# A change to a kernel

A Trainium2 kernel in raw Bass. Each change is traced through the code before it is run; then its result is given, and at the end why.

## The inputs

From the reference program:

~~~python
D_MODEL = 2048
BATCH = 1
SEQ = 512
DEPTH = 1
HEAD_DIM = 64
N_Q_HEADS = 16
N_KV_HEADS = 4
Q_PER_KV = N_Q_HEADS // N_KV_HEADS
ATTN_WIDTH = N_Q_HEADS * HEAD_DIM
KV_WIDTH = N_KV_HEADS * HEAD_DIM
WINDOW = 128
BLOCK = 128
ROPE_THETA = 500000.0
ROT_DIM = HEAD_DIM // 4
CONV_WIDTH = D_MODEL // 2
CONV_K = 3
N_MEM = 256
X_HEADS = 4
X_HEAD_DIM = 128
X_WIDTH = X_HEADS * X_HEAD_DIM
D_FF = -(-8 * D_MODEL // (3 * 256)) * 256
IN_SIZES = (ATTN_WIDTH, KV_WIDTH, KV_WIDTH, CONV_WIDTH, CONV_WIDTH, CONV_WIDTH, D_MODEL, D_MODEL)
IN_WIDTH = sum(IN_SIZES)
EPS = 1e-6
kernel_name = "hybrid_swa_sink_shortconv_gated_merge"
_drawn_inputs = setup_inputs
def setup_inputs(seed: int = 0) -> dict:
    key = jax.random.key(seed)
    ks = jax.random.split(key, 20)
    f32 = jnp.float32
    def nrm(k, shape, scale):
        return jax.random.normal(k, shape, f32) * scale
    L, D = DEPTH, D_MODEL
    return {
        "x": nrm(ks[0], (BATCH, SEQ, D), 1.0),
        "mem": nrm(ks[1], (BATCH, N_MEM, D), 1.0),
        "g_mix": 1.0 + nrm(ks[2], (L, D), 0.02),
        "w_in": nrm(ks[3], (L, D, IN_WIDTH), D ** -0.5),
        "conv_w": nrm(ks[4], (L, CONV_K, CONV_WIDTH), CONV_K ** -0.5),
        "sinks": nrm(ks[5], (L, N_Q_HEADS), 0.5),
        "w_attn_o": nrm(ks[6], (L, ATTN_WIDTH, D), ATTN_WIDTH ** -0.5),
        "w_conv_o": nrm(ks[7], (L, CONV_WIDTH, D), CONV_WIDTH ** -0.5),
        "w_out": nrm(ks[8], (L, D, D), D ** -0.5),
        "g_xattn": 1.0 + nrm(ks[9], (L, D), 0.02),
        "g_mem": 1.0 + nrm(ks[10], (L, D), 0.02),
        "w_xq": nrm(ks[11], (L, D, X_WIDTH), D ** -0.5),
        "w_xkv": nrm(ks[12], (L, D, 2 * X_WIDTH), D ** -0.5),
        "w_xo": nrm(ks[13], (L, X_WIDTH, D), X_WIDTH ** -0.5),
        "g_ffn": 1.0 + nrm(ks[14], (L, D), 0.02),
        "w_gate_up": nrm(ks[15], (L, D, 2 * D_FF), D ** -0.5),
        "w_down": nrm(ks[16], (L, D_FF, D), D_FF ** -0.5),
        "g_final": 1.0 + nrm(ks[17], (D,), 0.02),
    }
def setup_inputs(seed=0):
    import zlib
    import numpy as np
    out = dict(_drawn_inputs(seed))
    spreads = {}
    factors = {'g_mix': 2.914,
     'sinks': 64.0,
     'g_xattn': 8.0,
     'g_mem': 8.0,
     'g_ffn': 14.119,
     'g_final': 7.987}
    for name, (base, spread) in spreads.items():
        noise = np.random.default_rng([zlib.crc32(name.encode()), seed]).standard_normal(out[name].shape)
        drawn = base * np.exp(spread * noise) if base else spread * noise
        out[name] = __import__('jax').numpy.asarray(drawn.astype(out[name].dtype))
    for name, factor in factors.items():
        out[name] = (out[name] * factor).astype(out[name].dtype)
    return out
~~~

## The kernel

This version passes the check below. Parts that the changes do not touch are left out, as marked.

~~~python
from contextlib import ExitStack
import numpy as np
import concourse.bass as bass
from concourse import mybir
F32 = mybir.dt.float32
F32R = mybir.dt.float32r
ACT = mybir.ActivationFunctionType
ALU = mybir.AluOpType
P = 128
D = 2048
SEQ = 512
NMEM = 256
# ... lines 13 to 21 left out
THETA = 500000.0
CONV = D // 2
CT = CONV // P
TAPS = 3
XH = 4
XHD = 128
FF = -(-8 * D // (3 * 256)) * 256
HT = FF // P
HH = HT // 2
EPS = 1e-6
NEG = -3.0e38
Q0 = 0
K0 = NQ * HD
CB0 = K0 + 2 * NKV * HD
CC0 = CB0 + CONV
CH0 = CC0 + CONV
GA0 = CH0 + CONV
GC0 = GA0 + D
B_QKV = 0
B_CONV = B_QKV + 3 * KT
B_MERGE = B_CONV + 6 * KT
MERGE_BLOCKS = 2 * KT + 2 * CT
B_WOUT = B_MERGE + 4 * MERGE_BLOCKS
B_XQ = B_WOUT + 4 * KT
B_XK = B_XQ + KT
B_XV = B_XK + KT
B_XO = B_XV + KT
B_G0 = B_XO + 4 * XH
B_U0 = B_G0 + KT
B_DOWN = B_U0 + KT
G_QKV = 0
G_CONV = 3
G_MERGE = 9
G_WOUT = G_MERGE + 16
G_XQ = G_WOUT + 4
G_XK = G_XQ + 1
G_XV = G_XK + 1
G_XO = G_XV + 1
G_G0 = G_XO + 4
G_U0 = G_G0 + 1
G_DOWN = G_U0 + 1
G_LAST = G_DOWN + 4
RAW = 4
SPL = 4
KP = KT // 2
TH = SEQ // 2
BLOCKS = HT - 4
SLOTS = 8
XUNITS = XH * TT
UNITS = PAIRS * TT
def x_units(k):
# ... lines 73 to 80 stand in the diff
        order += cycle_products(b)
    return {p: 2 * n for n, p in enumerate(order)}, 2 * len(order)
def rope_table():
    inv = (THETA ** (-np.arange(0, ROT, 2, dtype=np.float32) / np.float32(ROT))).astype(np.float32)
    ang = np.arange(SEQ, dtype=np.float32)[:, None] * inv[None, :]
    return np.concatenate([np.cos(ang), np.sin(ang)], axis=1).astype(np.float32)
def build(nc, x, mem, g_mix, w_in, conv_w, sinks, w_attn_o, w_conv_o, w_out, g_xattn, g_mem,
          w_xq, w_xkv, w_xo, g_ffn, w_gate_up, w_down, g_final, rope, out):
    with ExitStack() as ctx:
        def sem(name):
            return ctx.enter_context(nc.semaphore(name))
        KB = 1024
        base = -(-nc.sbuf_base // 32) * 32
        size = 200 * KB + 7552
        ctx.enter_context(nc.sbuf_tensor("arena", [P, size + base - nc.sbuf_base], mybir.dt.uint8))
        def at(name, off, shape, dt=F32):
            return nc.alloc_sbuf_tensor_at(name, shape, dt, offset=base + off)
        h_hi = at("h_hi", 0, [P, KT, SEQ], F32R)
        h_lo = at("h_lo", 32 * KB, [P, KT, SEQ], F32R)
        raw = at("raw", 64 * KB, [P, RAW, 2, 512])
        w_hi = at("w_hi", 80 * KB, [P, SPL, 512], F32R)
        w_lo = at("w_lo", 88 * KB, [P, SPL, 512], F32R)
        x_sq = at("x_sq", 96 * KB, [P, D])
        k_hi = at("k_hi", 96 * KB, [P, NKV, SEQ], F32R)
        k_lo = at("k_lo", 104 * KB, [P, NKV, SEQ], F32R)
        v_hi = at("v_hi", 112 * KB, [P, TT, NKV, 2, HD], F32R)
        v_lo = at("v_lo", 120 * KB, [P, TT, NKV, 2, HD], F32R)
        acc = at("acc", 96 * KB, [P, KT, SEQ])
        mem_n = at("mem_n", 96 * KB, [P, MT, D])
        mem_sq = at("mem_sq", 112 * KB, [P, D])
        x_nat = at("x_nat", 128 * KB, [P, TT, D])
        conv_t = at("conv_t", 128 * KB, [P, CT, 2, SEQ], F32R)
        stage = at("stage", 128 * KB, [P, TT, 8, HD])
        kdup = at("kdup", 136 * KB, [P, TT, NKV, 2, HD])
        rtmp = at("rtmp", 152 * KB, [P, 4, 8, HALF])
        probs = at("probs", 144 * KB, [P, 3, 2, 256])
        v_c = at("v_c", 150 * KB, [P, 4, SEQ])
        pt_lo = at("pt_lo", 158 * KB, [P, 2, 2, P], F32R)
        q_s = at("q_s", 160 * KB, [P, PAIRS, 2, SEQ], F32R)
        attn_t = at("attn_t", 160 * KB, [P, PAIRS, 2, SEQ], F32R)
        mrg_t = at("mrg_t", 128 * KB, [P, KT, 2, SEQ], F32R)
        mem_t = at("mem_t", 128 * KB, [P, KT, 2, NMEM], F32R)
        xo_t = at("xo_t", 128 * KB, [P, XH, 2, SEQ], F32R)
        xq_t = at("xq_t", 160 * KB, [P, XH, SEQ])
        kx = at("kx", 168 * KB, [P, XH, NMEM])
        vx = at("vx", 172 * KB, [P, MT, XH * XHD])
        px = at("px", 176 * KB, [P, XUNITS, NMEM])
        h_both = at("h_both", 0, [P, 2, KT, SEQ], F32R)
        s_hi_ = [at(f"s{n}_hi", (128 + 16 * i) * KB, [P, KP, TH], F32R) for i, n in enumerate((1, 2, 3, 4))]
        s_lo_ = [at(f"s{n}_lo", (136 + 16 * i) * KB, [P, KP, TH], F32R) for i, n in enumerate((1, 2, 3, 4))]
        s_f_ = [at(f"s{n}_f", (136 + 16 * i) * KB, [P, KP, TH]) for i, n in enumerate((1, 2, 3, 4))]
# ... lines 132 to 173 left out
        def operand(name, kp):
            if name in ("P1", "P2", "P4"):
                kt, n = 2 * kp + (name != "P1"), slice(TH * (name == "P4"), TH * (name == "P4") + TH)
                return h_hi[:, kt, n], h_lo[:, kt, n]
            i = {"Q5": 0, "P6": 1, "P7": 2, "P3": 3}[name]
            return s_hi_[i][:, kp, :], s_lo_[i][:, kp, :]
        def weights(name, b):
            return braw[b % 2][:, {"P1": 0, "Q5": 0, "P6": 0, "P4": 0, "P7": 1, "P2": 2, "P3": 3}[name], :, :]
        NUMBER, HALVES = product_counts()
        SNAP_A, SNAP_B, SNAP_C = 0, 1, 2
        PLACES = [s_res[:, i, :, :] for i in range(12)] + [h_both[:, :, k, :] for k in range(0, KT, 2)]
        PLACES += [h_both[:, :, k, :] for k in range(1, KT, 2)] + [s_res[:, i, :, :] for i in (14, 15)]
        def place(h):
            return h if h < len(PLACES) else h - len(PLACES)
        hid_dram = nc.dram_tensor("hidden_spilled", [HT, P, 2, SEQ], F32, kind="Internal").ap()
        acc_dram = nc.dram_tensor("residual_spilled", [4, P, 4, SEQ], F32, kind="Internal").ap()
# ... lines 190 to 263 left out
        s_ald = [sem(f"residual_reloaded{c}") for c in range(4)]
# ... lines 265 to 267 left out
        s_bused = sem("block_weights_used")
# ... lines 269 to 283 left out
        s_hsp = [sem(f"hidden_spilled{i}") for i in range(2)]
        s_hld = [sem(f"hidden_loaded{i}") for i in range(len(PLACES))]
# ... lines 286 to 293 left out
        def _(sp):
            sp.dma_start(x_nat[:, 0, :], x[0, 0:P, :]).then_inc(s_x[0], 16)
            for i, g in enumerate((g_mix, g_xattn, g_mem, g_ffn)):
                sp.dma_start(prow[KT * i:KT * i + KT, :], g.rearrange("l (k p) -> (l k) p", p=P)).then_inc(s_prow, 16)
            sp.dma_start(prow[4 * KT:4 * KT + TAPS * CT, :],
                         conv_w.rearrange("l t (k p) -> (l t k) p", p=P)).then_inc(s_prow, 16)
            for t in range(1, TT):
                sp.dma_start(x_nat[:, t, :], x[0, t * P:(t + 1) * P, :]).then_inc(s_x[t], 16)
            def load(n0, per, i, c, w, row, col):
                n = n0 + c
                free = 2 * (n - RAW) + 2
                if i is None:
                    if n >= RAW:
                        sp.wait_ge(s_lo, free)
                    src = w[row:row + 256, col:col + 512].rearrange("(b p) n -> p b n", p=P)
                    sp.dma_start(raw[:, n % RAW, :, :], src).then_inc(s_raw[n % RAW], 16)
                else:
                    need = sp.to_reg(i * (2 * per) + free)
                    src = w[bass.ds(row, 256), bass.ds(col, 512)].rearrange("(b p) n -> p b n", p=P)
                    sp.dma_start(raw[:, n % RAW, :, :], src).wait_op(s_lo, need, "sem-ge").then_inc(s_raw[n % RAW], 16)
            wi, wc, wa, wo = w_in[0], w_conv_o[0], w_attn_o[0], w_out[0]
            for g, col in enumerate((Q0, Q0 + 512, K0)):
                for c in range(KT // 2):
                    load(B_QKV // 2 + 8 * g, 0, None, c, wi, 256 * c, col)
                    if g == 0 and c == RAW - 1:
                        sp.dma_start(cs[:, :, :, :].rearrange("p t a e -> p t (a e)"),
                                     rope.rearrange("(t p) e -> p t e", p=P)).then_inc(s_small, 16)
                        sp.dma_start(snk[:, :], sinks.partition_broadcast(P)[:, 0, :]).then_inc(s_small, 16)
            with sp.Fori(0, 2) as i:
# ... lines 323 to 325 left out
            with sp.Fori(0, 4) as i:
                n = B_MERGE // 2
                for w, col, chunks in ((wi, GC0, 8), (wc, 0, 4), (wi, GA0, 8), (wa, 0, 4)):
                    for c in range(chunks):
                        load(n, MERGE_BLOCKS // 2, i, c, w, 256 * c, i * 512 + col)
                    n += chunks
            with sp.Fori(0, 4) as i:
                for c in range(8):
                    load(B_WOUT // 2, 8, i, c, wo, 256 * c, i * 512)
            for n, w, col in ((B_XQ, w_xq[0], 0), (B_XK, w_xkv[0], 0), (B_XV, w_xkv[0], 512)):
                for c in range(8):
                    load(n // 2, 0, None, c, w, 256 * c, col)
            for g in range(4):
                for c in range(2):
                    load(B_XO // 2 + 2 * g, 0, None, c, w_xo[0], 256 * c, 512 * g)
            wgu, wd = w_gate_up[0], w_down[0]
            for c in range(8):
                load(B_G0 // 2, 0, None, c, wgu, 256 * c, 0)
            for c in range(8):
                load(B_U0 // 2, 0, None, c, wgu, 256 * c, FF)
            halves = wgu.rearrange("(k e p) n -> e p k n", e=2, p=P)
            def block_load(b, q):
                if b == 0:
                    sp.wait_ge(s_lo, B_U0 + 8 + 2 * q + 2)
                elif b == 1:
                    sp.wait_ge(s_sf, 16)
                    sp.wait_ge(s_asp[0], 16)
                    sp.wait_ge(s_asp[1], 16)
                else:
                    sp.wait_ge(s_blo, NUMBER[("P7", "P4", "P3")[0 if q == 1 else 2 if q == 3 else 1], b - 2] + 2)
                col = (4 + b) * P + FF * (q % 2)
                sp.dma_start(braw[b % 2][:, q, :, :], halves[q // 2][:, :, col:col + P]).then_inc(s_braw[b % 2][q], 16)
            for q in range(4):
                block_load(0, q)
            for b in range(1, BLOCKS):
                for q in (1, 0, 2, 3):
                    block_load(b, q)
            def hidden_load(h):
                n = place(h)
                if h >= len(PLACES):
                    sp.wait_ge(s_used, B_DOWN + 3 * HH + n + 1 - (G_DOWN + 3))
                elif h < 4:
                    sp.wait_ge(s_bused, NUMBER["Q5", BLOCKS - 1] + 2)
                elif h < 8:
                    sp.wait_ge(s_bused, NUMBER["P6", BLOCKS - 1] + 2)
                elif h < 12:
                    sp.wait_ge(s_bused, NUMBER["P7", BLOCKS - 1] + 2)
                else:
                    sp.wait_ge(s_bused, HALVES)
                sp.wait_ge(s_hsp[h % 2], 16 * (h // 2 + 1))
                sp.dma_start(PLACES[n].bitcast(F32), hid_dram[h]).then_inc(s_hld[n], 16)
            def down_load(hh, c, p):
                load((B_DOWN + HH * (4 * hh + c)) // 2, 0, None, p, wd, hh * HH * P + 256 * p, 512 * c)
# ... lines 379 to 395 stand in the diff
            for m in range(2 * TT):
                t, f = m // 2, slice((m % 2) * (D // 2), (m % 2 + 1) * (D // 2))
                sp.wait_ge(s_y, 2 * (m + 1))
                sp.dma_start(out[0, t * P:(t + 1) * P, f], y_out[:, t, f]).then_inc(s_out, 16)
            sp.wait_ge(s_out, 16 * 2 * TT)
        @block.gpsimd
        def _(pool):
            pool.memset(ident[:, :], 0.0).then_inc(s_const0, 1)
            pool.memset(mask[:, :], 0.0).then_inc(s_const0, 1)
            pool.memset(ones[:, :], 1.0).then_inc(s_const, 1)
            pool.wait_ge(s_const0, 2)
            pool.affine_select(out=ident[:, :], in_=ident[:, :], compare_op=ALU.not_equal, fill=1.0,
                               base=0, pattern=[[-1, P]], channel_multiplier=1).then_inc(s_const, 1)
            pool.affine_select(out=mask[:, :], in_=mask[:, :], compare_op=ALU.is_gt, fill=NEG,
                               base=0, pattern=[[1, 256]], channel_multiplier=-1).then_inc(s_const0, 1)
            pool.wait_ge(s_const0, 3)
            pool.affine_select(out=mask[:, :], in_=mask[:, :], compare_op=ALU.is_ge, fill=NEG,
                               base=P, pattern=[[-1, 256]], channel_multiplier=1).then_inc(s_const, 1)
            pool.wait_ge(s_mlo, KT)
            pool.dma_start(mem_n[:, :, :], mem[0].rearrange("(t p) n -> p t n", p=P)).then_inc(s_mem, 16)
            for c in range(4):
                pool.wait_ge(s_hs, KT + 4 * c + 4)
                pool.dma_start(acc_dram[c], acc[:, 4 * c:4 * c + 4, :]).then_inc(s_asp[c], 16)
            for h in range(HT):
                pool.wait_ge(s_alo, h + 1)
                pool.dma_start(hid_dram[h], hid_t[:, h % 2, :, :].bitcast(F32)).then_inc(s_hsp[h % 2], 16)
            pool.wait_ge(s_bused, HALVES)
            pool.dma_start(gfin[:, :], g_final.partition_broadcast(P)).then_inc(s_gfin, 16)
        @block.tensor
        def _(pe):
            def wait_block(b0, per, i, k):
                pe.wait_ge(s_lo, b0 + k + 1 + (i * per if i is not None else 0))
            def columns(bk, k, n, hi, lo, width=SEQ, wait_bank=None, first=0):
                s = (first + k) % SPL
                for j in range(4):
                    if k == 0 and wait_bank:
                        wait_bank(j)
                    c = slice(j * P, (j + 1) * P)
                    o_ = bk[j][:, 0:width]
                    pe.matmul(o_, w_hi[:, s, c], hi, start=(k == 0), stop=False)
                    pe.matmul(o_, w_hi[:, s, c], lo, start=False, stop=False)
                    mm = pe.matmul(o_, w_lo[:, s, c], hi, start=False, stop=(k == n - 1))
                    if k == n - 1:
                        mm.then_inc(s_done, 1)
                if k < n - 1:
                    mm.then_inc(s_used, 1)
            def rows(bk, k, n, hi, lo, tiles, inc, wait_bank=None):
                s = k % SPL
                for j in range(tiles):
                    if k == 0 and wait_bank:
                        wait_bank(j)
                    c = slice(j * P, (j + 1) * P)
                    pe.matmul(bk[j][:, :], hi[:, c], w_hi[:, s, :], start=(k == 0), stop=False)
                    pe.matmul(bk[j][:, :], hi[:, c], w_lo[:, s, :], start=False, stop=False)
                    mm = pe.matmul(bk[j][:, :], lo[:, c], w_hi[:, s, :], start=False, stop=(k == n - 1))
# ... lines 451 to 561 left out
            with pe.Fori(0, 4) as i:
                b, g = B_MERGE, G_MERGE
                for kind in range(4):
                    n = KT if kind % 2 == 0 else CT
                    for k in range(n):
                        wait_block(b, MERGE_BLOCKS, i, k)
                        if kind % 2 == 0:
                            hi, lo = h_hi[:, k, :], h_lo[:, k, :]
                        else:
# ... lines 571 to 573 left out
                            hi, lo = src[:, k, 0, :], src[:, k, 1, :]
                        columns(banks(g), k, n, hi, lo, wait_bank=freed(g, 16, i))
# ... lines 576 to 666 left out
            def product(name, b):
                if name == "P1":
# ... lines 669 to 673 left out
                elif name == "Q5":
# ... lines 675 to 678 left out
                    elif b == 1:
# ... lines 680 to 682 left out
                elif name == "P2":
# ... lines 684 to 688 left out
                elif name == "P6":
                    r = reg_a[b % 2]
                    pe.wait_ge(s_ca, b + 1)
                elif name == "P7":
                    r = reg_a[b % 2]
                    pe.wait_ge(s_cb, b + 1)
                elif name == "P4":
# ... lines 696 to 700 left out
                n, on = NUMBER[name, b], name in ("P6", "P7", "P4", "P3")
                for half in range(2):
                    pe.wait_ge(s_blo, n + half + 1)
                    w_h, w_l = slot_hi[(n + half) % SLOTS], slot_lo[(n + half) % SLOTS]
# ... lines 705 to 709 left out
                    mm.then_inc(s_bused, 1)
            product("P1", 0)
            product("Q5", 0)
            for b in range(BLOCKS):
                for name, n in cycle_products(b):
                    product(name, n)
            for hh in range(2):
                for c in range(4):
                    g = G_DOWN + 4 * hh + c
                    b0 = B_DOWN + HH * (4 * hh + c)
                    if hh == 0 and c < 2:
                        pe.wait_ge(s_g2, BLOCKS)
                        pe.wait_ge(s_u1, BLOCKS)
                        pe.wait_ge(s_g1, BLOCKS)
                    for k in range(HH):
                        h = hh * HH + k
                        wait_block(b0, 0, None, k)
                        if c == 0:
                            pe.wait_ge(s_hld[place(h)], 16 * (1 + (h >= len(PLACES))))
                        act = PLACES[place(h)]
                        columns(banks(g), k, HH, act[:, 0, :], act[:, 1, :], wait_bank=freed(g), first=b0)
            FB = banks(G_LAST)
            square_sums(FB[0], 3 * KT)
            for m in range(TT * 4):
# ... lines 734 to 741 left out
                for q in range(4):
                    mm = pe.transpose(bk[:, q * P:(q + 1) * P], acc[:, 4 * kg + q, t * P:(t + 1) * P], ident[:, :])
                mm.then_inc(s_fT, 1)
        @block.scalar
        def _(act):
            def hi(b0, g, k, gain=None, per=0, gper=0, i=None):
                n = (b0 + k) // 2
                s = (b0 + k) % SPL
                if k % 2 == 0:
                    act.wait_ge(s_raw[n % RAW], 16 * (n // RAW + 1) + (i * (2 * per) if i is not None else 0))
                if k == SPL - 1 and g:
                    act.wait_ge(s_done, 4 * g + (i * (4 * gper) if i is not None else 0))
                elif b0 + k >= SPL:
                    before = g if k >= SPL else g - 1
                    act.wait_ge(s_used, b0 + k - SPL + 1 - before + (i * (per - gper) if i is not None else 0))
                sc = 1.0 if gain is None else gain[:, k:k + 1]
                nc.scalar.activation(w_hi[:, s, :], raw[:, n % RAW, (b0 + k) % 2, :], ACT.Copy, scale=sc).then_inc(s_hi, 1)
            def group(b0, g, n, gain=None, per=0, gper=0, i=None, after=None):
                for k in range(n):
                    hi(b0, g, k, gain, per, gper, i)
# ... lines 762 to 790 left out
            for g in range(3):
                for k in range(KT):
                    hi(B_QKV + KT * g, G_QKV + g, k, gmix)
# ... lines 794 to 825 left out
            for g in range(6):
                for k in range(KT):
                    hi(B_CONV + KT * g, G_CONV + g, k, gmix)
# ... lines 829 to 839 left out
                    elif 0 <= slot - 9 < UNITS:
# ... lines 841 to 849 left out
            def merged_hi(k):
# ... lines 851 to 856 left out
                nc.scalar.activation(mrg_t[:, k, 0, :], acc[:, k, :], ACT.Copy).then_inc(s_mhi, 1)
# ... lines 858 to 868 left out
            for k in range(KT):
                hi(M + KT + CT, G + 2, k, gmix)
# ... lines 871 to 881 left out
            def wout_after(t):
                j = t % 4
                h_part(t, tile4[:, j, :])
                square(t, tile4[:, j, :], acc[:, 12 + j, :])
            for k in range(KT):
                hi(B_WOUT, G_WOUT, k)
                if k >= 6 and k < 14:
                    merged_hi(k + 2)
            for c in range(1, 4):
                for k in range(KT):
                    hi(B_WOUT + KT * c, G_WOUT + c, k)
# ... lines 893 to 911 left out
            for k in range(KT):
                hi(B_XQ, G_XQ, k, gx)
# ... lines 914 to 922 left out
            for k in range(KT):
                hi(B_XK, G_XK, k, gm)
# ... lines 925 to 938 left out
            for k in range(KT):
                hi(B_XV, G_XV, k, gm)
# ... lines 941 to 943 left out
            for k in range(XH - 1):
                hi(B_XO, G_XO, k)
# ... lines 946 to 948 left out
            hi(B_XO, G_XO, XH - 1)
# ... lines 950 to 953 left out
            for n in range(4, 16):
                hi(B_XO + n // 4 * 4, G_XO + n // 4, n % 4)
                if n >= 7:
                    h_part(KT + n - 7, acc[:, n - 7, :])
            def ffn_input(t):
# ... lines 959 to 961 left out
                nc.scalar.activation(acc[:, t, :], acc[:, t, :], ACT.Copy, scale=gf[:, t:t + 1]).then_inc(s_u, 1)
# ... lines 963 to 966 left out
            for k in range(KT):
                hi(B_G0, G_G0, k)
                if k < 7:
                    h_part(KT + 9 + k, acc[:, 9 + k, :])
                if 6 <= k < 14:
                    for t in (2 * (k - 6), 2 * (k - 6) + 1):
                        square(KT + t, acc[:, t, :], tile4[:, t % 4, :])
                if k >= 10:
                    ffn_input(k - 10)
            def hidden_hi(h):
                act.wait_ge(s_upp, h + 1)
                if h >= 2:
                    act.wait_ge(s_hsp[h % 2], 16 * (h // 2))
                nc.scalar.activation(hid_t[:, h % 2, 0, :], up_t[:, h % 2, :], ACT.Copy).then_inc(s_ahi, 1)
            for k in range(KT):
                hi(B_U0, G_U0, k)
                if k == 0:
                    root(4, rcol[:, :], rtm[:, :])
                if k == 2:
                    rbc_out(A[0], 3)
                if 4 <= k < 8:
                    gate(G_G0, ACT.Silu)(k - 4)
                if k < 10:
                    ffn_input(6 + k)
                if k in (1, 4, 8, 12):
                    combination_hi((1, 4, 8, 12).index(k))
            def block_hi(name, b):
                for half in range(2):
                    n = NUMBER[name, b] + half
                    if n < 3:
                        act.wait_ge(s_used, B_DOWN + n - SPL + 1 - (G_DOWN - 1))
                    elif n < SLOTS:
                        act.wait_ge(s_done, 4 * G_DOWN)
                    else:
                        act.wait_ge(s_bused, n - SLOTS + 1)
                    if half == 0:
                        if name in ("P1", "P2", "P3"):
                            act.wait_ge(s_braw[b % 2][{"P1": 0, "P2": 2, "P3": 3}[name]], 16 * (b // 2 + 1))
                        else:
                            act.wait_ge({"Q5": s_x1, "P6": s_x2, "P7": s_x3, "P4": s_x4}[name], b + 1)
                    nc.scalar.activation(slot_hi[n % SLOTS], weights(name, b)[:, 4 * half:4 * half + 4, :], ACT.Copy).then_inc(s_bhi, 1)
            def copy_p1(b):
                act.wait_ge(s_bused, NUMBER["P1", b] + 2)
                if b >= 2:
                    act.wait_ge(s_g1, b - 1)
                elif b == 1:
                    act.wait_ge(s_upp, 4)
                nc.scalar.activation(snap[b % 2][SNAP_A], reg_a[b % 2][:, 0:TH], ACT.Copy).then_inc(s_ca, 1)
            def copy_p1_p6(b):
                act.wait_ge(s_bused, NUMBER["P6", b] + 2)
                if b >= 2:
                    act.wait_ge(s_u1, b - 1)
                nc.scalar.activation(snap[b % 2][SNAP_B], reg_a[b % 2][:, 0:TH], ACT.Copy).then_inc(s_cb, 1)
            def copy_p1_p6_p7(b):
                act.wait_ge(s_bused, NUMBER["P7", b] + 2)
                if b >= 2:
                    act.wait_ge(s_u2, b - 1)
                nc.scalar.activation(snap[b % 2][SNAP_C], reg_a[b % 2][:, 0:TH], ACT.Copy).then_inc(s_cc, 1)
            def silu(b):
                act.wait_ge(s_g1n, b + 1)
                act.wait_ge(s_g2, b + 1)
# ... lines 1028 to 1056 stand in the diff
            for c in range(1, 5):
                group(B_DOWN + HH * c, G_DOWN + c, HH)
            def f_sq(c):
                def f(j):
                    act.wait_ge(s_freed, 4 * (G_LAST + c) + j + 1)
                    square(2 * KT + 4 * c + j, acc[:, 4 * c + j, :], tile4[:, j, :])
                return f
            for c in range(1, 4):
                group(B_DOWN + HH * (4 + c), G_LAST + c, HH, after=f_sq(c - 1))
            nc.scalar.activation(rtm2[:, :], rmem[:, :], ACT.Sqrt)
            for j in range(4):
                f_sq(3)(j)
            root(5, rcol[:, :], rtm[:, :])
        @block.vector
        def _(dve):
            step = [0]
            def link(ins):
                ins.then_inc(s_v, 1)
                step[0] += 1
                dve.wait_ge(s_v, step[0])
            def rsqrt(n, dst, var, tmp, total):
                nc.vector.tensor_scalar(var, total, 1.0 / D, EPS, ALU.mult, ALU.add).then_inc(s_var, 1)
                dve.wait_ge(s_root, n)
                link(nc.vector.reciprocal(dst, dst))
                link(nc.vector.tensor_tensor(tmp, dst, dst, ALU.mult))
                link(nc.vector.tensor_tensor(tmp, tmp, var, ALU.mult))
                link(nc.vector.tensor_scalar(tmp, tmp, -0.5, 1.5, ALU.mult, ALU.add))
                return nc.vector.tensor_tensor(dst, dst, tmp, ALU.mult)
            def lo(b0, per, i, k, g=None):
                n = (b0 + k) // 2
                s = (b0 + k) % SPL
                dve.wait_ge(s_hi, b0 + k + 1 + (i * per if i is not None else 0))
                src = raw[:, n % RAW, (b0 + k) % 2, :]
                if g is None:
                    nc.vector.tensor_tensor(w_lo[:, s, :], src, w_hi[:, s, :], ALU.subtract).then_inc(s_lo, 1)
                else:
                    nc.vector.scalar_tensor_tensor(w_lo[:, s, :], src, g[:, k:k + 1], w_hi[:, s, :],
                                                   ALU.mult, ALU.subtract).then_inc(s_lo, 1)
            def group(b0, n, g=None, per=0, i=None, after=None):
                for k in range(n):
                    lo(b0, per, i, k, g)
                    if after and n > 4 and 3 <= k < 7:
                        after(k - 3)
                if after and n <= 4:
                    for j in range(4):
                        after(j)
            def out_of(g, j, per=0, i=None):
                dve.wait_ge(s_freed, 4 * g + j + 1 + (i * per if i is not None else 0))
            def done(g, j, per=0, i=None):
                dve.wait_ge(s_done, 4 * g + j + 1 + (i * per if i is not None else 0))
            for m in range(TT * 4):
# ... lines 1108 to 1138 left out
            for k in range(KT):
                lo(B_QKV, 0, None, k, gmix)
# ... lines 1141 to 1162 left out
            for g in (1, 2):
                for k in range(KT):
                    lo(B_QKV + KT * g, 0, None, k, gmix)
# ... lines 1166 to 1236 left out
            for g in range(6):
                for k in range(KT):
                    lo(B_CONV + KT * g, 0, None, k, gmix)
# ... lines 1240 to 1269 left out
            def branch_out(g, first, gates, t, per=0, gper=0, i=None):
                def f(j):
                    done(g, j, per, i)
                    dve.wait_ge(s_gate, gates + j + 1 + (i * gper if i is not None else 0))
                    dst = acc[:, t + j, :] if i is None else acc[:, bass.ds(i * 4 + t + j, 1), :].rearrange("p a n -> p (a n)")
# ... lines 1275 to 1281 left out
            for k in range(KT):
                lo(M, 0, None, k, gmix)
# ... lines 1284 to 1295 left out
            def merged_lo(k):
                dve.wait_ge(s_mhi, k + 1)
                nc.vector.tensor_tensor(mrg_t[:, k, 1, :], acc[:, k, :], mrg_t[:, k, 0, :], ALU.subtract).then_inc(s_mlo, 1)
            group(M + KT, CT, None, after=gate_out(G))
            for k in range(KT):
                lo(M + KT + CT, 0, None, k, gmix)
# ... lines 1302 to 1328 left out
            def wout_after(c, k):
                if k in (5, 7, 9, 11):
                    t = 4 * c + (k - 5) // 2
                    h_part(t, tile4[:, t % 4, :])
                    add_square(t, acc[:, 12 + t % 4, :])
# ... lines 1334 to 1336 left out
            for k in range(KT):
                lo(B_WOUT, 0, None, k)
# ... lines 1339 to 1342 left out
            for c in range(1, 4):
                for k in range(KT):
                    lo(B_WOUT + KT * c, 0, None, k)
# ... lines 1346 to 1362 left out
            for k in range(KT):
                lo(B_XQ, 0, None, k, gx)
# ... lines 1365 to 1386 left out
            for k in range(KT):
                lo(B_XK, 0, None, k, gm)
# ... lines 1389 to 1393 left out
            for k in range(KT):
                lo(B_XV, 0, None, k, gm)
# ... lines 1396 to 1404 left out
            for k in range(XH - 1):
                lo(B_XO, 0, None, k)
            done(G_XV, 1)
            nc.vector.tensor_copy(vx[:, 0, :], banks(G_XV)[0][:, :]).then_inc(s_freed, 2)
            lo(B_XO, 0, None, XH - 1)
# ... lines 1410 to 1412 left out
            def xo_after(n):
                t = n - 6
                if 0 <= t < KT:
                    h_sum(G_XO + t // 4, KT + t, acc[:, t, :])
                if 1 <= t < KT + 1:
                    h_part(KT + t - 1, acc[:, t - 1, :])
            for n in range(4, 16):
                lo(B_XO + n // 4 * 4, 0, None, n % 4)
                xo_after(n)
            def combinations(c):
                dve.wait_ge(s_u, 4 * c + 4)
                ks = slice(2 * c, 2 * c + 2)
                u = acc[:, 4 * c:4 * c + 4, :].rearrange("p (k e) n -> p e k n", e=2)
# ... lines 1426 to 1438 left out
            for k in range(KT):
                lo(B_G0, 0, None, k)
# ... lines 1441 to 1448 left out
            def hidden_lo(h):
                dve.wait_ge(s_ahi, h + 1)
                nc.vector.tensor_tensor(hid_t[:, h % 2, 1, :], up_t[:, h % 2, :], hid_t[:, h % 2, 0, :], ALU.subtract).then_inc(s_alo, 1)
            for k in range(KT):
                lo(B_U0, 0, None, k)
# ... lines 1454 to 1459 left out
            def first_hidden(j):
                done(G_U0, j)
                dve.wait_ge(s_gate, 32 + j + 1)
                if j >= 2:
                    dve.wait_ge(s_alo, j - 1)
                nc.vector.tensor_tensor(up_t[:, j % 2, :], banks(G_U0)[j][:, :], rbc[:, :], ALU.mult).then_inc(s_freed, 1)
                dve.wait_ge(s_freed, 4 * G_U0 + j + 1)
                nc.vector.tensor_tensor(up_t[:, j % 2, :], up_t[:, j % 2, :], tile4[:, j, :], ALU.mult).then_inc(s_upp, 1)
            def block_lo(name, b):
                for half in range(2):
                    n = NUMBER[name, b] + half
                    dve.wait_ge(s_bhi, n + 1)
                    nc.vector.tensor_tensor(slot_lo[n % SLOTS], weights(name, b)[:, 4 * half:4 * half + 4, :], slot_hi[n % SLOTS],
                                            ALU.subtract).then_inc(s_blo, 1)
            def sum_x1(b):
                dve.wait_ge(s_braw[b % 2][1], 16 * (b // 2 + 1))
                dve.wait_ge(s_blo, NUMBER["P1", b] + 2)
                w = braw[b % 2]
                nc.vector.tensor_tensor(w[:, 0, :, :], w[:, 0, :, :], w[:, 1, :, :], ALU.add).then_inc(s_x1, 1)
            def sum_x2(b):
                dve.wait_ge(s_braw[b % 2][3], 16 * (b // 2 + 1))
                dve.wait_ge(s_blo, NUMBER["Q5", b] + 2)
                w = braw[b % 2]
                nc.vector.tensor_tensor(w[:, 0, :, :], w[:, 0, :, :], w[:, 3, :, :], ALU.add).then_inc(s_x2, 1)
            def sum_x3(b):
                dve.wait_ge(s_x1, b + 1)
                w = braw[b % 2]
                nc.vector.tensor_tensor(w[:, 1, :, :], w[:, 1, :, :], w[:, 3, :, :], ALU.add).then_inc(s_x3, 1)
            def sum_x4(b):
                dve.wait_ge(s_blo, NUMBER["P6", b] + 2)
                w = braw[b % 2]
                nc.vector.tensor_tensor(w[:, 0, :, :], w[:, 0, :, :], w[:, 2, :, :], ALU.add).then_inc(s_x4, 1)
            def gate_first(b):
                dve.wait_ge(s_ca, b + 1)
                dve.wait_ge(s_bused, NUMBER["P2", b] + 2)
                dve.wait_ge(s_upp, b + 3)
                g = gate_t[:, b % 2, 0:TH]
                nc.vector.tensor_tensor(g, reg_b[b % 2][:, 0:TH], snap[b % 2][SNAP_A], ALU.add).then_inc(s_g1, 1)
                dve.wait_ge(s_g1, b + 1)
                nc.vector.tensor_tensor(g, g, rbc[:, 0:TH], ALU.mult).then_inc(s_g1n, 1)
            def gate_second(b):
                dve.wait_ge(s_bused, NUMBER["P4", b] + 2)
                dve.wait_ge(s_upp, b + 3)
                nc.vector.tensor_tensor(gate_t[:, b % 2, TH:SEQ], reg_a[b % 2][:, 0:TH], rbc[:, TH:SEQ], ALU.mult).then_inc(s_g2, 1)
            def up_second(b):
                dve.wait_ge(s_cc, b + 1)
                dve.wait_ge(s_alo, b + 3)
                nc.vector.tensor_tensor(up_t[:, b % 2, TH:SEQ], reg_c[b % 2][:, 0:TH], snap[b % 2][SNAP_C], ALU.subtract).then_inc(s_u2, 1)
            def up_first(b):
                dve.wait_ge(s_bused, NUMBER["P3", b] + 2)
                dve.wait_ge(s_cb, b + 1)
                dve.wait_ge(s_alo, b + 3)
                nc.vector.tensor_tensor(up_t[:, b % 2, 0:TH], reg_c[b % 2][:, 0:TH], snap[b % 2][SNAP_B], ALU.subtract).then_inc(s_u1, 1)
            def up_scaled(b):
                dve.wait_ge(s_u1, b + 1)
                dve.wait_ge(s_u2, b + 1)
                nc.vector.tensor_tensor(up_t[:, b % 2, :], up_t[:, b % 2, :], rbc[:, :], ALU.mult).then_inc(s_un, 1)
            def hidden_out(b):
                dve.wait_ge(s_silu, b + 1)
                dve.wait_ge(s_un, b + 1)
                nc.vector.tensor_tensor(up_t[:, b % 2, :], up_t[:, b % 2, :], gate_t[:, b % 2, :], ALU.mult).then_inc(s_upp, 1)
            block_lo("P1", 0)
# ... lines 1522 to 1552 stand in the diff
                            hidden_out(b - 1)
                        gate_first(b)
                        if b:
# ... lines 1556 to 1569 stand in the diff
            def down_out(c):
                def f(j):
                    done(G_DOWN + c, j)
                    t = 4 * c + j
                    if j == 0:
                        dve.wait_ge(s_ald[c], 16)
                    nc.vector.tensor_tensor(acc[:, t, :], acc[:, t, :], banks(G_DOWN + c)[j][:, :], ALU.add).then_inc(s_freed, 1)
                return f
            for c in range(1, 5):
                group(B_DOWN + HH * c, HH, after=down_out(c - 1))
            def last_sum(t):
                g, j = G_LAST + t // 4, t % 4
                done(g, j)
                nc.vector.tensor_tensor(acc[:, t, :], acc[:, t, :], banks(g)[j][:, :], ALU.add).then_inc(s_freed, 1)
            def last_square(t):
                add_square(2 * KT + t, tile4[:, t % 4, :])
            for c in range(1, 4):
                for k in range(HH):
                    lo(B_DOWN + HH * (4 + c), 0, None, k)
                    if 3 <= k < 7:
                        last_sum(4 * c - 7 + k)
                    if 7 <= k < 11:
                        last_square(4 * c - 11 + k)
            last_sum(12)
            last_sum(13)
            for t in range(14, KT):
                last_sum(t)
                last_square(t - 2)
            last_square(KT - 2)
            last_square(KT - 1)
            FB = banks(G_LAST)
            rstd(3, FB[0])
            dve.wait_ge(s_gfin, 16)
            for m in range(TT * 4):
                t, kg = divmod(m, 4)
                bk = bank[(m + 1) % 8] if FB is A else bank[(m + 5) % 8]
                dve.wait_ge(s_fT, m + 1)
                f = slice(512 * kg, 512 * kg + 512)
                nc.vector.scalar_tensor_tensor(y_out[:, t, f], bk[:, :], rcol[:, t:t + 1], gfin[:, f],
                                               ALU.mult, ALU.mult).then_inc(s_y, 1)
_INS = ["x", "mem", "g_mix", "w_in", "conv_w", "sinks", "w_attn_o", "w_conv_o", "w_out", "g_xattn", "g_mem",
        "w_xq", "w_xkv", "w_xo", "g_ffn", "w_gate_up", "w_down", "g_final"]
def kernel(**inputs):
    import concourse.bacc as bacc
    from concourse.bass_utils import run_bass_kernel_spmd
    nc = bacc.Bacc("TRN2", target_bir_lowering=False, num_devices=1)
    arrays, args = {}, []
    for name in _INS:
        a = np.ascontiguousarray(inputs[name])
        arrays[f"in_{name}_dram"] = a
        args.append(nc.dram_tensor(f"in_{name}_dram", a.shape, mybir.dt.from_np(a.dtype), kind="ExternalInput").ap())
# ... lines 1621 to 1626 left out
~~~

## The check

Each version is built for the chip and then run in the instruction-level simulator with its race detector on. The run must end, and the outputs must be finite and agree with the reference within bounds. A version can fail by a data race, a semaphore race, a deadlock, NaN or inf, wrong values, a read of memory that it has not written, or a refusal by the build. The simulator fills memory that was never written with NaN and refuses most reads of bytes that still belong to an earlier tile.

## Change 1, to the kernel above

~~~diff
--- before.py
+++ after.py
@@ -73,8 +73,9 @@
     first = [(3 * max(b - 1, 0) + 1) // 2 for b in (k, k + 1)]
     return range(min(first[0], XUNITS), min(first[1], XUNITS)) if k >= 1 else range(0)
 def cycle_products(b):
-    more = b + 1 < BLOCKS
-    return [("P2", b), ("P6", b)] + [("P1", b + 1)] * more + [("P7", b)] + [("Q5", b + 1)] * more + [("P4", b), ("P3", b)]
+    if b + 1 == BLOCKS:
+        return [("P2", b), ("P6", b), ("P7", b), ("P4", b), ("P3", b)]
+    return [("P2", b), ("P6", b), ("P1", b + 1), ("P7", b), ("Q5", b + 1), ("P4", b), ("P3", b)]
 def product_counts():
     order = [("P1", 0), ("Q5", 0)]
     for b in range(BLOCKS):
@@ -379,17 +380,23 @@
             for p in range(RAW):
                 sp.wait_ge(s_blo, NUMBER["P7" if p == 1 else "P3" if p == 3 else "P4", BLOCKS - 2] + 2)
                 sp.dma_start(raw[:, p, :, :], wd[256 * p:256 * p + 256, 0:512].rearrange("(b p) n -> p b n", p=P)).then_inc(s_raw[p], 16)
-            for h in range(len(PLACES)):
+            for h in range(12):
                 hidden_load(h)
-            for i in range(2):
-                sp.wait_ge(s_hsp[i], 16 * (HT // 2))
-            for c in range(4):
-                sp.dma_start(acc[:, 4 * c:4 * c + 4, :], acc_dram[c]).then_inc(s_ald[c], 16)
             for hh in range(2):
                 for c in range(4):
                     for p in range(HH // 2):
+                        if hh == 0 and c == 0 and 4 <= p < 9:
+                            hidden_load(2 * p + 4)
+                            hidden_load(2 * p + 5)
                         if hh or c or p >= RAW:
                             down_load(hh, c, p)
+                        if hh == 0 and 1 <= c < 3 and p < 4:
+                            hidden_load(HH + 4 * (c - 1) + p)
+                        if hh == 0 and p == 9:
+                            if c == 0:
+                                for i in range(2):
+                                    sp.wait_ge(s_hsp[i], 16 * (HT // 2))
+                            sp.dma_start(acc[:, 4 * c:4 * c + 4, :], acc_dram[c]).then_inc(s_ald[c], 16)
                         if hh and c == 0 and 2 * p + len(PLACES) < HT:
                             hidden_load(len(PLACES) + 2 * p)
                             hidden_load(len(PLACES) + 2 * p + 1)
@@ -1028,29 +1035,30 @@
                 nc.scalar.activation(gate_t[:, b % 2, :], gate_t[:, b % 2, :], ACT.Silu).then_inc(s_silu, 1)
             block_hi("P1", 0)
             block_hi("Q5", 0)
-            hidden_hi(0)
-            hidden_hi(1)
-            copy_p1(0)
             for b in range(BLOCKS):
                 for name, n in cycle_products(b):
                     block_hi(name, n)
                     if name == "P2" and b == 0:
-                        hidden_hi(2)
-                        hidden_hi(3)
-                    if name == "P6" and b:
-                        silu(b - 1)
+                        copy_p1(0)
+                    if name == "P6":
+                        if b:
+                            silu(b - 1)
+                        else:
+                            hidden_hi(0)
+                            hidden_hi(1)
                     if name == "P7":
                         copy_p1_p6(b)
-                        if b:
-                            hidden_hi(3 + b)
+                        hidden_hi(3 + b if b else 2)
+                    if name == "Q5" and b == 0:
+                        hidden_hi(3)
                     if name == "P4":
                         copy_p1_p6_p7(b)
                         if b + 1 < BLOCKS:
                             copy_p1(b + 1)
+            for k in range(SPL):
+                act.wait_ge(s_bused, HALVES - SLOTS + k + 1)
+                hi(B_DOWN, G_DOWN, k)
             silu(BLOCKS - 1)
-            for k in range(SPL):
-                act.wait_ge(s_bused, HALVES - SLOTS + k + 1 if (HALVES + k) % SLOTS < SPL else HALVES)
-                hi(B_DOWN, G_DOWN, k)
             hidden_hi(HT - 1)
             for k in range(SPL, HH):
                 hi(B_DOWN, G_DOWN, k)
@@ -1522,31 +1530,33 @@
             sum_x1(0)
             block_lo("Q5", 0)
             sum_x2(0)
-            first_hidden(0)
-            first_hidden(1)
-            hidden_lo(0)
-            first_hidden(2)
-            hidden_lo(1)
-            first_hidden(3)
             for b in range(BLOCKS):
                 for name, n in cycle_products(b):
                     block_lo(name, n)
                     if name == "P2":
                         sum_x3(b)
+                        if b == 0:
+                            first_hidden(0)
+                            first_hidden(1)
+                        elif b == 1:
+                            hidden_lo(3)
                         if b:
                             gate_second(b - 1)
-                        else:
-                            hidden_lo(2)
-                            hidden_lo(3)
                     if name == "P6":
                         if b:
                             up_first(b - 1)
                         sum_x4(b)
                         if b:
                             up_scaled(b - 1)
+                        else:
+                            hidden_lo(0)
+                            first_hidden(2)
+                            hidden_lo(1)
                     if name == "P1":
                         if b:
                             hidden_out(b - 1)
+                        else:
+                            first_hidden(3)
                         sum_x1(n)
                     if name == "P7":
                         if b + 1 == BLOCKS:
@@ -1556,14 +1566,16 @@
                             hidden_lo(3 + b)
                     if name == "Q5":
                         sum_x2(n)
+                        if b == 0:
+                            hidden_lo(2)
                     if name == "P4":
                         up_second(b)
+            for k in range(SPL):
+                lo(B_DOWN, 0, None, k)
             gate_second(BLOCKS - 1)
             up_first(BLOCKS - 1)
             up_scaled(BLOCKS - 1)
             hidden_out(BLOCKS - 1)
-            for k in range(SPL):
-                lo(B_DOWN, 0, None, k)
             hidden_lo(HT - 1)
             for k in range(SPL, HH):
                 lo(B_DOWN, 0, None, k)
~~~

### Trace

1. The hunks in order.
- `cycle_products` is rewritten as two lists.
- SP: up front, `hidden_load` covers only 0..11. The rest go between `down_load` calls, and each `acc` quarter reloads at p == 9 (`s_hld`, `s_hsp`, `s_ald`).
- ACT: `copy_p1(0)`, `hidden_hi(0)` and `hidden_hi(1)` move into cycle 0, and `hidden_hi(2)` and `hidden_hi(3)` move later within it. The four `hi(B_DOWN, ...)` move before `silu(39)`, with a simpler `s_bused` wait.
- DVE: `first_hidden(0..3)`, `hidden_lo(0)` and `hidden_lo(1)` move into cycle 0, `hidden_lo(2)` moves later within it, and `hidden_lo(3)` moves into cycle 1. The four `lo(B_DOWN, ...)` move before `gate_second(39)`.

2. Constants. FF = 22*256 = 5632, so HT = 44, HH = 22, BLOCKS = 40. Products number 2 + 39*7 + 5 = 280, so HALVES = 560. Both forms of `cycle_products` give P2, P6, P1(b+1), P7, Q5(b+1), P4, P3, and for b = 39 the five without P1 and Q5. NUMBER starts P1(0)=0, Q5(0)=2, P2(0)=4, P6(0)=6, P1(1)=8, P7(0)=10, Q5(1)=12, P4(0)=14, P3(0)=16. It is unchanged.

3. Is every hidden tile loaded once? PLACES has 12+8+8+2 = 30 entries. Up front: 0..11. At c=0, p=4..8, `2*p+4` and `2*p+5` give 12..21. At c=1, p=0..3 gives 22..25, and c=2 gives 26..29. At hh=1 the old lines give 30..43 into places 0..13, waiting on `s_used`. No tile is missing or repeated.

4. Can SP block PE in the first down group? PE at k=12 needs `s_hld[12]`, issued before `down_load(0,0,4)`, which carries k=8,9. Tiles 20 and 21 precede p=8 (k=16,17). Tiles 12 to 29 wait `s_bused` HALVES, which PE reaches without any down weight. The p=4 load waits for `s_lo` at B_DOWN+2, from the early `lo` pair. This closes.

5. `acc` reload. At c=0, p=9, SP waits 16*22 on both `s_hsp`, so all 44 tiles must be spilled. Tile 43 needs `hidden_hi(43)` and `hidden_lo(43)`, each before k=4 on its engine. The p=9 load itself needs `lo` k=11, already after those. No cycle. HALVES was waited on earlier by tile 12, so both protections of the old place remain. `down_out(0)` runs in group c=1 at k=3, after `s_ald[0]` is issued; for c=1,2,3 the reload at p=9 likewise precedes the next group's loads. Each semaphore has one increment of 16.

6. `hi(B_DOWN, k)` wait. The old condition `(HALVES + k) % SLOTS < SPL` is k < 4 for HALVES = 560, always true for k=0..3, so the dropped branch was never taken. The wait is 553+k. B_DOWN = 496, divisible by 4, so weight slot k meets block slot k, last used by halves 552+k. `copy_p1_p6_p7(39)` already waited for P7(39)+2 = 556, so ACT does not stall. `raw` pairs 0 and 1 wait only on `s_blo` of cycle 38.

7. Is anything lost by `lo(B_DOWN, 0..3)` before `gate_second(39)`? PE used to learn through `s_lo` 497 that `hidden_out(39)` had finished. Now it may start sooner. The remaining waits are `s_g2`, `s_u1`, `s_g1` at 40 for c < 2. They cover the last readers of `reg_a`, `reg_b` and `reg_c`; `up_second(39)` is earlier than `up_first(39)` on DVE, a queue the Trainium skill's PSUM page calls strict FIFO. ACT's copies of `reg_a` precede P4. Whether `gate_t` or `up_t` sits in PSUM is in left-out lines; nothing printed puts them there. The `act` operands have their own `s_hld` waits.

8. Start of DVE. Order: P1(0), Q5(0), P2(0), first_hidden(0), (1); P6(0), hidden_lo(0), first_hidden(2), hidden_lo(1); P1(1), first_hidden(3); P7(0), gate_first(0); Q5(1), hidden_lo(2); P4(0), up_second(0); P3(0), P2(1), hidden_lo(3). `first_hidden(2)` needs `s_alo` 1 and `first_hidden(3)` needs 2: both are issued before. `gate_first(0)` needs `s_upp` 3: four have been issued. `up_second(0)` needs `s_alo` 3, from hidden_lo(2); `up_second(1)` needs 4, from hidden_lo(3). The reuse of `up_t[0]` and `up_t[1]` is ordered.

9. ACT against it. P2(0) halves 4,5 need only `s_done`. Then `copy_p1(0)` needs `s_bused` 2, so PE must run P1(0). P6(0), then hidden_hi(0), (1) with `s_upp` 2. P1(1) halves 8,9 need `s_bused` 1,2. P7(0) needs 3,4; copy_p1_p6(0) needs 8; hidden_hi(2) needs `s_upp` 3 and `s_hsp[0]` 16, both from earlier DVE work. Q5(1) needs 5,6 and `s_x1` 2, after first_hidden(3). hidden_hi(3) needs `s_upp` 4 and `s_hsp[1]` 16. P4(0) needs 7,8. All met.

10. Could P1(0) on PE wait for a bank that only first_hidden(2) or (3) frees? That would be a cycle, since P6(0) follows `copy_p1(0)` on ACT. PE's waits for P1 are left out; the explicit b == 1 branch of Q5 suggests that the G_U0 banks are met by the second set, but this does not settle it.

11. `copy_p1(0)` formerly followed `hidden_hi(1)`, hence `s_upp` 2. Now only `s_bused` 2 guards `snap[0]`. Does `snap[0]` share bytes with `tile4[0]` or `[1]`, which first_hidden(0) and (1) read? The allocation is left out. `copy_p1(1)` has an explicit `s_upp` 4 although hidden_hi(3) precedes it, and b = 0 has none, which speaks for a private `snap[0]`.

12. Middle and last trips. For b=20, hidden_out(19) on P1, hidden_hi(23) and hidden_lo(23) on P7 are as before. For b=39, hidden_out(38) comes on P7, then silu(39) after the four `hi`, waiting `s_g1n` and `s_g2` 40; DVE reaches gate_second(39) after four `lo` fed by `hi` already issued. No cycle.

13. Weighing: every printed count closes. The riskiest new access is `copy_p1(0)` writing `snap[0]` without the `s_upp` 2 order; its explicit waits by case suggest it is safe, though the layout is unseen. The early PE start is covered by `s_g2`, `s_u1`, `s_g1`. A pass is the forecast, a data race the main alternative.

Verdict before the run: it passes the check (chance of passing: 70 in 100).

### Result

The version passed the check. It also gave the right result on a Trainium2 chip.

## Why change 1 passed

A near version deadlocked:

~~~text
DeadlockException: Deadlock detected!
simulate(): machine quiescent with 44 timeline(s) still parked — deadlock:
  core 0 I-1043: parked on SemWait { wait: SyncWait { sync_type: semaphore, id: 190, ant_name: Some("block_weights_used"), wait_mode: sem_ge_imm, wait_value: Some(556), wait_reg: None }, receive_overhead_ns: 0 }
  core 0 I-14289: parked on SemWait { wait: SyncWait { sync_type: semaphore, id: 189, ant_name: Some("block_weights_lo_ready"), wait_mode: sem_ge_imm, wait_value: Some(553), wait_reg: None }, receive_overhead_ns: 29 }
~~~

From that version to this one:

~~~diff
--- before.py
+++ after.py
@@ -75,5 +75,5 @@
 def cycle_products(b):
     if b + 1 == BLOCKS:
-        return [("P6", b), ("P2", b), ("P7", b), ("P4", b), ("P3", b)]
+        return [("P2", b), ("P6", b), ("P7", b), ("P4", b), ("P3", b)]
     return [("P2", b), ("P6", b), ("P1", b + 1), ("P7", b), ("Q5", b + 1), ("P4", b), ("P3", b)]
 def product_counts():
~~~

The tightest point is the last cycle, b = 39, where ACT and DVE meet through two semaphores. On ACT, `silu(b - 1)` follows `block_hi("P6", 39)` and waits for `s_g2` at 39. On DVE that increment comes from `gate_second(b - 1)`, which follows `block_lo("P2", 39)`. The list `[("P2", b), ("P6", b), ("P7", b), ("P4", b), ("P3", b)]` makes ACT issue `block_hi("P2", 39)` before `silu(38)`. DVE can then finish `block_lo("P2", 39)` and run `gate_second(38)`, whose `s_bused` wait of 548 needs only P4(38).

The near version puts P6 first, on halves 550 and 551, and P2 on 552 and 553. By the code, ACT parks in `silu(38)` before `block_hi("P2", 39)`, DVE parks in `block_lo("P2", 39)` on `s_bhi` 553, and `gate_second(38)` stands behind it. PE then lacks half 552, which matches `block_weights_lo_ready` at 553. The printed `block_weights_used` 556 is likely SP in `hidden_load(8)`, which waits P7(39)+2. The message prints neither the ACT nor the DVE wait, so that pair is read from the code. The rule, that each engine's stream must issue what the other's earlier wait needs, comes from the code. The chip run gave the right result.

The trace in hindsight. The forecast was right, but the deciding crossing was not traced. Step 2 correctly found that both forms give the same order with P2 ahead of P6; no step then tested `silu(b - 1)` against `gate_second(b - 1)` within a cycle, and step 12 covers only `silu(39)`.

Step 9, "P2(0) halves 4,5 need only `s_done`": half 4 also waits for `s_braw[0][2]` at 16. Step 9, "both from earlier DVE work": `s_hsp[0]` is raised by Pool's DMA after `s_alo` 1.

Step 6 (slot overlap), step 7 (place of `gate_t` and `up_t`) and steps 10 and 11 rested on left-out lines or inference. The result shows no hang or reported race from the doubts of steps 10 and 11; it does not reveal the layout.

To carry over. When a change rewrites the order of products that ACT and DVE both walk, check for each cycle, the last included, that ACT issues the `block_hi` which DVE needs before its gate step ahead of the `silu` that waits for that gate.
